# A change to a kernel

A Trainium2 kernel in Tile for eight cores. Each change is traced through the code before it is run; then its result is given, and at the end why.

## The inputs

From the reference program:

~~~python
D_MODEL = 1024
BATCH = 1
SEQ = 512
DEPTH = 1
MEM_LEN = 256
MIX_WIDTH = 768
N_BRANCHES = 3
RNN_BLOCKS = 8
RNN_BLOCK = MIX_WIDTH // RNN_BLOCKS
RNN_CONV = 4
LRU_C = 8.0
GLA_HEADS = 4
GLA_DK = MIX_WIDTH // 2 // GLA_HEADS
GLA_DV = MIX_WIDTH // GLA_HEADS
GLA_LOW_RANK = 16
GLA_NORMALIZER = 16.0
GLA_CHUNK = 64
MEM_HEADS = 4
MEM_HEAD_DIM = MIX_WIDTH // MEM_HEADS
D_FF = 3 * D_MODEL
FFN_CONV = 3
EPS = 1e-6
IN_SPLITS = (MIX_WIDTH, GLA_HEADS * GLA_DK, GLA_HEADS * GLA_DK, GLA_HEADS * GLA_DV,
             GLA_HEADS * GLA_DV, GLA_LOW_RANK, MEM_HEADS * MEM_HEAD_DIM, N_BRANCHES * D_MODEL)
N_IN = sum(IN_SPLITS)
kernel_name = "hybrid_rglru_gla_memxattn_convffn"
~~~

## The kernel

This version passes the check below. Lines that stand in the diff are not repeated here, as marked.

~~~python
import concourse.bass as bass
import concourse.tile as tile
from concourse import mybir
BF = mybir.dt.bfloat16
F32 = mybir.dt.float32
A = mybir.AluOpType
ACT = mybir.ActivationFunctionType
ALL8 = ("core_a", "core_b", "hbm")
EPS = 1e-6
ET = mybir.EngineType
NLE = "natural_log_exp_and_others"
EXPO = "exp_and_others"
GELU = "gelu_apprx_tanh_and_others"
def input_shard_spec():
    return {
        "rnn_conv_w": (None, None, ALL8),
        "rnn_conv_b": (None, ALL8),
        "rg_w_a": (None, ALL8, None, None),
        "rg_b_a": (None, ALL8, None),
        "rg_w_x": (None, ALL8, None, None),
        "rg_b_x": (None, ALL8, None),
        "rg_lambda": (None, ALL8),
        "gla_w_decay": (None, None, ("core_a", "core_b")),
        "gla_b_decay": (None, ("core_a", "core_b")),
        "gla_norm": (None, ALL8),
        "w_branch": (None, None, None, ALL8),
        "w_out": (None, None, ALL8),
        "norm_ffn": (None, ALL8),
        "w_down": (None, None, ALL8),
        "final_norm": (ALL8,),
    }
def kernel(tc, ins, outs):
    nc = tc.nc
    out = outs[0]
    x = ins["x"]
    mem = ins["mem"]
    w_in = ins["w_in"]
    w_kv = ins["w_mem_kv"]
    w_up = ins["w_up"]
    sp, act, dve, pool, pe = nc.sync, nc.scalar, nc.vector, nc.gpsimd, nc.tensor
    pid_s = sp.partition_id()
    pid_g = pool.partition_id()
    half_off = (pe.partition_id() % 2) * 256
    half2 = (dve.partition_id() % 2) * 2
    with (
        tc.sbuf_pool(name="w", bufs=1) as wp,
        tc.psum_pool(name="ps", bufs=8) as pp,
    ):
        def T(shape, dt, name, tag=None, bufs=None):
            kw = {}
            if tag:
                kw["tag"] = tag
            if bufs:
                kw["bufs"] = bufs
            return wp.tile(shape, dt, name=name, **kw)
        def PS(name):
            return pp.tile([128, 512], F32, name=name, tag="mm")
        ga = T([96, 8, 512], BF, "ga")
        gb = T([96, 8, 512], BF, "gb")
        gc = T([96, 8, 2, 256], BF, "gc")
# ... lines 61 to 67 stand in the diff
                replica_groups=[list(range(8))],
                shared_outs=[t[:] for t in recv],
                sems=len(recv),
            ) as cc,
            tc.manual_schedule(engines={ET.PE, ET.Activation, ET.DVE, ET.Pool, ET.SP}),
        ):
            sem_of = {id(t): s for t, s in zip(recv, cc.sems)}
            def gather(dst, src):
                s = sem_of[id(dst)]
                pat = "R p f -> S p R f" if len(dst.shape) == 3 else "R p a f -> S p R a f"
                inc = cc.remote_dma_broadcast_einops(dst[:], src, remote_sem=s, repeat=pat)
                cc.wait_inc(s, inc, acquire=[dst[:]])
            act.preload_act_table_set(NLE)
            ident = T([128, 128], BF, "ident")
            pool.memset(ident[:], 0.0)
            pool.affine_select(out=ident[:], in_=ident[:], compare_op=A.not_equal, fill=1.0, base=0,
                               pattern=[[-1, 128]], channel_multiplier=1)
            ones = T([128, 128], BF, "ones")
            dve.memset(ones[:], 1.0)
            cst = T([128, 4], F32, "cst")
            dve.memset(cst[:, 0:1], EPS)
            dve.memset(cst[:, 1:2], 1.0)
            dve.memset(cst[:, 2:3], 1e-30)
            dve.memset(cst[:, 3:4], -1.3862943611198906)
            c_eps, c_one, c_tiny, c_lnq = (cst[:, i:i + 1] for i in range(4))
            mhalf = T([128, 2], F32, "mhalf")
            dve.memset(mhalf[:], -0.5)
            rmask = T([96, 8, 64], F32, "rmask", tag="tR")
            dve.memset(rmask[:], 1.0)
            dve.memset(rmask[:, :, 0:1], 0.0)
            zz = T([112, 3 + 512], BF, "zz")
            dve.memset(zz[0:96, 0:3], 0.0)
            def pload(shape, dt, name, src, sub=None):
# ... lines 101 to 121 stand in the diff
            memt = T([128, 2, 1024], BF, "memt", tag="tG")
            def kcols(src, c0, n):
                return src[0, :, bass.ds(c0, n)].rearrange("(k p) n -> p k n", p=128)
            def wcols(name, src, c0, n):
                t = T([128, 8, n], BF, name)
                sp.dma_start(out=t[:], in_=kcols(src, c0, n))
                return t
            head = pid_s // 2
            other = pid_s + 1 - 2 * (pid_s % 2)
            wrd = T([128, 8, 112], BF, "wrd")
            sp.dma_start(out=wrd[:, :, 0:96], in_=kcols(w_in, pid_s * 96, 96))
            sp.dma_start(out=wrd[:, :, 96:112], in_=w_in[0, :, 3072:3088].rearrange("(k p) n -> p k n", p=128))
            for j in range(2):
                sp.dma_start(out=memt[:, j, :], in_=mem[0, j * 128:(j + 1) * 128, :])
            wqkv = T([128, 8, 384], BF, "wqkv", tag="tQ")
            for i, c0 in enumerate((head * 96 + 1152, head * 96 + 768, pid_s * 96 + 1536, other * 96 + 1536)):
                sp.dma_start(out=wqkv[:, :, i * 96:(i + 1) * 96], in_=kcols(w_in, c0, 96))
            wk, wq, wv = wqkv[:, :, 0:96], wqkv[:, :, 96:192], wqkv[:, :, 192:384]
            wg = wcols("wg", w_in, pid_s * 96 + 2304, 96)
            wkv = T([128, 8, 2, 192], BF, "wkv", tag="tW")
            for e in range(2):
                sp.dma_start(out=wkv[:, :, e, :], in_=kcols(w_kv, head * 192 + 768 * e, 192))
            wmq = wcols("wmq", w_in, head * 192 + 3088, 192)
            wgt = [wcols(f"wgt{n}", w_in, pid_s * 128 + (3856 + 1024 * n), 128) for n in range(3)]
            wb = T([96, 3, 8, 128], BF, "wb")
            for n in (0, 1, 2):
                sp.dma_start(out=wb[:, n], in_=ins["w_branch"][0, n].rearrange("(r p) d -> p r d", p=96))
            xc = T([128, 4, 128], BF, "xc")
            sp.dma_start(out=xc[:], in_=x[0, :, bass.ds(pid_s * 128, 128)].rearrange("(j p) d -> p j d", p=128))
            wo = T([128, 8, 128], BF, "wo")
            sp.dma_start(out=wo[:], in_=ins["w_out"][0].rearrange("(k p) d -> p k d", p=128))
            wu = T([128, 8, 2, 384], BF, "wu")
            for gv in range(2):
                sp.dma_start(out=wu[:, :, gv, :], in_=kcols(w_up, pid_s * 384 + 3072 * gv, 384))
            wd = T([128, 8, 3, 128], BF, "wd", tag="tW")
            sp.dma_start(out=wd[:], in_=ins["w_down"][0].rearrange("(r p j) d -> p r j d", p=128, j=3))
            junk_a = T([128, 1024], BF, "junk_a")
            junk_v = T([128, 1024], BF, "junk_v", tag="tJ")
            def stat(eng, src, j, ssq):
                if eng is act:
                    act.activation(junk_a[:], src[:, j, :], ACT.Square, accum_out=ssq[:, j:j + 1])
                else:
                    dve.scalar_tensor_tensor(junk_v[:], src[:, j, :], 1.0, src[:, j, :], A.mult, A.mult,
                                             accum_out=ssq[:, j:j + 1])
            def rstd_small(rst, ssq):
                act.activation(rst, ssq, ACT.Ln, bias=c_eps, scale=1.0 / 1024)
                act.activation(rst, rst, ACT.Exp, scale=-0.5)
            def scaled(eng, dst, src, sc):
                if eng is act:
                    act.mul(dst, src, sc)
                else:
                    dve.tensor_scalar(dst, src, sc, None, A.mult)
            hT = T([128, 8, 512], BF, "hT", tag="tB")
            ssqx = T([128, 4], F32, "ssqx")
            rstx = T([128, 4], F32, "rstx")
            ones_f = T([128, 128], F32, "ones_f")
            dve.memset(ones_f[:], 1.0)
            def warm(n):
# ... lines 180 to 186 stand in the diff
                banks = [PS(f"trx{hx}{b}") for b in range(4)]
                for jj in range(2):
                    j = 2 * hx + jj
                    for k in range(8):
                        c0 = (k % 2) * 256 + jj * 128
                        pe.matmul(banks[k // 2][:, c0:c0 + 128], xt[:, j, k * 128:(k + 1) * 128], ident[:],
                                  start=True, stop=True)
                for k in range(8):
                    scaled(act if k // 2 % 2 == 0 else dve, hT[:, k, hx * 256:(hx + 1) * 256],
                           banks[k // 2][:, (k % 2) * 256:(k % 2 + 1) * 256], nmix_f[:, k:k + 1])
            stat(act, xt, 2, ssqx)
            stat(dve, xt, 3, ssqx)
            rstd_small(rstx[:], ssqx[:])
            dgx = T([128, 4, 128], F32, "dgx", tag="dg")
            for j in range(4):
                scaled(dve if j % 2 == 0 else act, dgx[:, j, :], ident[:], rstx[:, j:j + 1])
            def mm8(ps, m, w, k0=0, k1=8):
                for k in range(k0, k1):
                    pe.matmul(ps[0:m, :], w(k), hT[:, k, :], start=(k == 0), stop=(k == 7))
            def proj_T(w, m, name):
# ... lines 207 to 212 stand in the diff
                pe.matmul(ps_bc[:, j * 128:(j + 1) * 128], ones_f[:], dgx[:, j, :], start=True, stop=True)
            rbc = T([128, 512], F32, "rbc")
            act.copy(rbc[:], ps_bc[:])
            ssqm = T([128, 2], F32, "ssqm")
            rstm = T([128, 2], F32, "rstm")
            stat(dve, memt, 0, ssqm)
            dve.tensor_tensor(zz[:, 3:515], ps_rd[0:112, :], rbc[0:112, :], A.mult)
            stat(dve, memt, 1, ssqm)
            rdiag = T([96, 4, 96], BF, "rdiag")
# ... lines 222 to 231 stand in the diff
                               pattern=[[1, 128]], channel_multiplier=-1)
            pool.memset(mask[0:64, 64:128], 0.0)
            for gv in range(2):
                pool.dma_start(out=fcw_f[:, gv], in_=ins["ffn_conv_w"][0, :, bass.ds(pid_g * 384 + 3072 * gv, 384)].rearrange("k (p j) -> p k j", j=3))
# ... lines 236 to 258 stand in the diff
            act.preload_act_table_set(EXPO)
# ... lines 260 to 269 stand in the diff
            dve.tensor_tensor(kb[:], ps_k[0:96, :], rbc[0:96, :], A.mult)
            ps_q = proj_T(lambda k: wq[:, k, :], 96, "ps_q")
            ps_ra, ps_rx = PS("ps_ra"), PS("ps_rx")
            pe.matmul(ps_ra[0:96, :], rga[:], xr[:], start=True, stop=True)
            pe.matmul(ps_rx[0:96, :], rgx[:], xr[:], start=True, stop=True)
            ep = T([96, 512], F32, "ep")
            en = T([96, 512], F32, "en", tag="tF")
            act.activation(en[:], gcum[:], ACT.Exp, scale=-1.0 / 16)
            act.activation(ep[:], gcum[:], ACT.Exp, scale=1.0 / 16)
            ke = T([96, 512], BF, "ke")
            qe = T([96, 512], BF, "qe")
            dve.tensor_tensor(ke[:], kb[:], en[:], A.mult)
            dve.scalar_tensor_tensor(qb[:], ps_q[0:96, :], 96.0 ** -0.5, rbc[0:96, :], A.mult, A.mult)
            dve.tensor_tensor(qe[:], qb[:], ep[:], A.mult)
            vt = T([128, 4, 192], BF, "vt")
            def v_step(h2):
                ps = PS(f"ps_v{h2}")
                for jj in range(2):
                    j = 2 * h2 + jj
                    for k in range(8):
                        pe.matmul(ps[:, jj * 192:(jj + 1) * 192], hT[:, k, j * 128:(j + 1) * 128],
                                  wv[:, k, :], start=(k == 0), stop=(k == 7))
# ... lines 292 to 312 stand in the diff
                for e in range(2):
                    for j in range(2):
                        pe.matmul(ps[:, e * 256 + j * 128:e * 256 + (j + 1) * 128],
                                  memt[:, j, (2 * kk + e) * 128:(2 * kk + e + 1) * 128], ident[:], start=True, stop=True)
                for e in range(2):
                    k = 2 * kk + e
                    scaled(act if kk % 2 == 0 else dve, mT[:, k, :], ps[:, e * 256:(e + 1) * 256], nmem_f[:, k:k + 1])
            ps_kt = PS("ps_kt")
            for j in range(4):
                pe.matmul(ps_kt[:, j * 96:(j + 1) * 96], ke[:, j * 128:(j + 1) * 128], ident[0:96, 0:96],
                          start=True, stop=True)
            ket = T([128, 4, 96], BF, "ket")
            dve.tensor_copy(ket[:].rearrange("p a b -> p (a b)"), ps_kt[:, 0:384])
            ps_sc = PS("ps_sc")
            for j in range(4):
                s = slice(j * 128, (j + 1) * 128)
                pe.matmul(ps_sc[:, s], ke[:, s], qe[:, s], start=True, stop=True)
            scT = T([128, 4, 128], BF, "scT")
            dve.tensor_tensor(scT[:], ps_sc[:].rearrange("p (a b) -> p a b", a=4),
                              mask[:].unsqueeze(1).to_broadcast([128, 4, 128]), A.mult)
# ... lines 333 to 359 stand in the diff
            act.activation(ta[:], ta[:], ACT.Ln, bias=c_tiny[0:96], scale=-2.0)
            dve.tensor_tensor(ta[:], ta[:], l2[:], A.subtract)
            ps_bm = PS("ps_bm")
            for j in range(2):
                pe.matmul(ps_bm[0:96, j * 128:(j + 1) * 128], ones_f[:, 0:96], dgm[:, j, :], start=True, stop=True)
            ps_mk = PS("ps_mk")
            for e in range(2):
                for k in range(8):
                    pe.matmul(ps_mk[0:96, e * 256:(e + 1) * 256], wkv[:, k, 0, e * 96:(e + 1) * 96], mT[:, k, :],
                              start=(k == 0), stop=(k == 7))
            rbm = T([96, 256], F32, "rbm")
            act.copy(rbm[:], ps_bm[0:96, 0:256])
            mkT = T([96, 2, 256], BF, "mkT")
            dve.tensor_tensor(mkT[:], ps_mk[0:96, :].rearrange("p (a b) -> p a b", a=2),
                              rbm[:].unsqueeze(1).to_broadcast([96, 2, 256]), A.mult)
            act.activation(ta[:], ta[:], ACT.Exp, bias=c_lnq[0:96], scale=0.5)
            dve.tensor_tensor(thi[:], thi[:], ta[:], A.mult)
            oa = T([96, 512], BF, "oa")
            dve.tensor_tensor_scan(oa[:], aa[:], thi[:], 0.0, A.mult, A.add)
            gather(ga, oa[:])
            po = [PS("ps_o0"), PS("ps_o1")]
            for hf in range(2):
                for j in range(4):
                    s = slice(j * 128, (j + 1) * 128)
                    pe.matmul(po[hf][0:96, s], vt[:, j, hf * 96:(hf + 1) * 96], scT[:, j, :], start=(j == 0), stop=False)
                    for c in (2 * j, 2 * j + 1):
                        if c == 0:
                            continue
                        sc = slice(c * 64, (c + 1) * 64)
                        pe.matmul(po[hf][0:96, sc], st[:, c - 1, hf * 96:(hf + 1) * 96], qe[:, sc],
                                  start=False, stop=(c == 7))
            sq = T([96, 2, 512], BF, "sq", tag="tS0")
            for hf in range(2):
                act.activation(sq[:, hf, :], po[hf][0:96, :], ACT.Square)
            mqT = T([96, 2, 256], BF, "mqT")
            ps_mq = PS("ps_mq")
            for e in range(2):
                for k in range(8):
                    pe.matmul(ps_mq[0:96, e * 256:(e + 1) * 256], wmq[:, k, e * 96:(e + 1) * 96],
                              hT[:, k, bass.ds(half_off, 256)], start=(k == 0), stop=(k == 7))
            act.copy(mqT[:].rearrange("p a b -> p (a b)"), ps_mq[0:96, :])
            rown = T([128, 4], F32, "rown")
# ... lines 402 to 409 stand in the diff
            ps_s = PS("ps_s")
            for t in range(2):
                for e in range(2):
                    pe.matmul(ps_s[:, t * 256:(t + 1) * 256], mqT[:, e, t * 128:(t + 1) * 128], mkT[:, e, :],
                              start=(e == 0), stop=(e == 1))
            mx = T([128, 2], F32, "mx")
            sm = T([128, 2], F32, "sm")
            dve.reduce_max(mx[:], ps_s[:].rearrange("p (a b) -> p a b", a=2), axis=mybir.AxisListType.X)
            dve.tensor_tensor(mx[:], mx[:], rown[:, 2:4], A.mult)
            ro = T([96, 512], F32, "ro", tag="tD")
            act.activation(ro[:], ps_ss[0:96, :], ACT.Ln, bias=c_eps[0:96], scale=1.0 / 192)
            act.activation(ro[:], ro[:], ACT.Exp, scale=-0.5)
            pr = T([128, 2, 256], F32, "pr", tag="tJ")
            prb = T([128, 2, 256], BF, "prb")
            for t in range(2):
                act.activation(pr[:, t, :], ps_s[:, t * 256:(t + 1) * 256], ACT.Exp, bias=mx[:, t:t + 1],
                               scale=rown[:, t:t + 1], accum_out=sm[:, t:t + 1])
# ... lines 427 to 432 stand in the diff
            act.preload_act_table_set(GELU)
            mv = T([128, 2, 192], BF, "mv")
            ps_mv = PS("ps_mv")
            for e in range(2):
                for k in range(8):
                    pe.matmul(ps_mv[:, e * 192:(e + 1) * 192], mT[:, k, e * 128:(e + 1) * 128], wkv[:, k, 1, :],
                              start=(k == 0), stop=(k == 7))
            for e in range(2):
                act.mul(mv[:, e, :], ps_mv[:, e * 192:(e + 1) * 192], rstm[:, e:e + 1])
            thn = T([128, 3, 512], BF, "thn", tag="tG")
            def gate_step(n):
                ps = proj_T(lambda k: wgt[n][:, k, :], 128, f"ps_gt{n}")
                zt = T([128, 512], F32, f"zt{n}", tag="kq", bufs=2)
                dve.tensor_tensor(zt[:], ps[:], rbc[:], A.mult)
                act.activation(thn[:, n, :], zt[:], ACT.Tanh, scale=0.5)
            gate_step(0)
            ps_pt = PS("ps_pt")
            for m_ in range(2):
                for t in range(2):
                    pe.matmul(ps_pt[:, m_ * 256 + t * 128:m_ * 256 + (t + 1) * 128], prb[:, t, m_ * 128:(m_ + 1) * 128],
                              ident[:], start=True, stop=True)
            pT = T([128, 2, 256], BF, "pT")
            act.copy(pT[:].rearrange("p a b -> p (a b)"), ps_pt[:])
            gate_step(1)
            ps_oc = PS("ps_oc")
            for e in range(2):
                for m_ in range(2):
                    pe.matmul(ps_oc[0:96, e * 256:(e + 1) * 256], mv[:, m_, e * 96:(e + 1) * 96], pT[:, m_, :],
                              start=(m_ == 0), stop=(m_ == 1))
            oc = T([96, 2, 256], BF, "oc")
            act.copy(oc[:].rearrange("p a b -> p (a b)"), ps_oc[0:96, :])
# ... lines 464 to 512 stand in the diff
                    dve.tensor_scalar(dg[:], ident[:], rs[:, t:t + 1], None, A.mult)
                    pe.matmul(psb[:, t * 128:(t + 1) * 128], ones[:], dg[:], start=True, stop=True)
                act.copy(rbf[:, s, :], psb[:, 0:256])
# ... lines 516 to 590 stand in the diff
~~~

## The check

Each version is built for the chip and then run in the instruction-level simulator with its race detector on. The run must end, and the outputs must be finite and agree with the reference within bounds. A version can fail by a data race, a semaphore race, a deadlock, NaN or inf, wrong values, a read of memory that it has not written, or a refusal by the build. The simulator fills memory that was never written with NaN and refuses most reads of bytes that still belong to an earlier tile. Tile gives a tile its slot at its first write; tiles of one tag take their slots in the order in which the code first writes them, while other ready work may be reordered; a deadlock over slots is found when the kernel is built.

## Change 1, to the kernel above

~~~diff
--- before.py
+++ after.py
@@ -61,7 +61,7 @@
         gm = [T([128, 8, 256], BF, f"gm{s}") for s in range(2)]
         gx = [T([128, 8, 260], BF, f"gx{s}") for s in range(2)]
         gact = [[T([128, 8, 256], BF, f"gact{s}{j}") for j in range(3)] for s in range(2)]
-        gy = [T([128, 8, 260], BF, f"gy{s}") for s in range(2)]
+        gy = [T([128, 8, 130], BF, f"gy{q}") for q in range(4)]
         recv = [ga, gb, gc, *gm, *gx, *gact[0], *gact[1], *gy]
         with (
             tc.collective(
@@ -101,21 +101,28 @@
                 t = T(shape, dt, name)
                 pool.dma_start(out=t[:] if sub is None else sub(t), in_=src)
                 return t
-            nmix_f = pload([128, 8], F32, "nmix_f", ins["norm_mix"][0].rearrange("(k p) -> p k", p=128))
+            nrow = T([16, 128], BF, "nrow")
+            act.dma_start(out=nrow[0:8, :], in_=ins["norm_mix"][0].rearrange("(k p) -> k p", p=128))
+            act.dma_start(out=nrow[8:16, :], in_=ins["mem_norm"][0].rearrange("(k p) -> k p", p=128))
+            prow = T([10, 96], BF, "prow")
+            pool.dma_start(out=prow[0:4, :], in_=ins["rnn_conv_w"][0])
+            pool.dma_start(out=prow[4:5, :], in_=ins["gla_b_decay"][:, :])
+            pool.dma_start(out=prow[5:6, :], in_=ins["rnn_conv_b"][:, :])
+            pool.dma_start(out=prow[6:7, :], in_=ins["rg_lambda"][:, :])
+            pool.dma_start(out=prow[7:8, :], in_=ins["rg_b_a"][0])
+            pool.dma_start(out=prow[8:9, :], in_=ins["rg_b_x"][0])
+            pool.dma_start(out=prow[9:10, :], in_=ins["gla_norm"][:, :])
             wdec = pload([112, 96], BF, "wdec", ins["gla_w_decay"][0], lambda t: t[96:112, :])
-            bdec_f = pload([96, 1], F32, "bdec_f", ins["gla_b_decay"][0].unsqueeze(1))
-            rcw_f = pload([96, 4], F32, "rcw_f", ins["rnn_conv_w"][0].rearrange("k c -> c k"))
-            rcb_f = pload([96, 1], F32, "rcb_f", ins["rnn_conv_b"][0].unsqueeze(1))
-            rlam_f = pload([96, 1], F32, "rlam_f", ins["rg_lambda"][0].unsqueeze(1))
             rga = pload([96, 96], BF, "rga", ins["rg_w_a"][0, 0])
             rgx = pload([96, 96], BF, "rgx", ins["rg_w_x"][0, 0])
-            rba_f = pload([96, 1], F32, "rba_f", ins["rg_b_a"][0, 0].unsqueeze(1))
-            rbx_f = pload([96, 1], F32, "rbx_f", ins["rg_b_x"][0, 0].unsqueeze(1))
-            nmem_f = pload([128, 8], F32, "nmem_f", ins["mem_norm"][0].rearrange("(k p) -> p k", p=128))
-            gln_f = pload([96, 1], F32, "gln_f", ins["gla_norm"][0].unsqueeze(1))
             nffn_f = pload([128, 1], F32, "nffn_f", ins["norm_ffn"][0].unsqueeze(1))
             fcw_f = T([128, 2, 3, 3], F32, "fcw_f")
             fcb_f = T([128, 2, 3], F32, "fcb_f")
+            par_n = T([128, 16], F32, "par_n")
+            par_c = T([96, 10], F32, "par_c")
+            nmix_f, nmem_f = par_n[:, 0:8], par_n[:, 8:16]
+            rcw_f, bdec_f, rcb_f, rlam_f, rba_f, rbx_f, gln_f = (
+                par_c[:, a:b] for a, b in ((0, 4), (4, 5), (5, 6), (6, 7), (7, 8), (8, 9), (9, 10)))
             xt = T([128, 4, 1024], BF, "xt", tag="tA")
             for j in range(4):
                 sp.dma_start(out=xt[:, j, :], in_=x[0, j * 128:(j + 1) * 128, :])
@@ -180,7 +187,11 @@
                 ps = PS("warm")
                 for _ in range(n):
                     pe.matmul(ps[:], ones[:], ones[:].unsqueeze(1).to_broadcast([128, 4, 128]), start=True, stop=True)
-            warm(6)
+            warm(3)
+            ps_par = PS("ps_par")
+            pe.matmul(ps_par[:, 0:16], nrow[:], ident[0:16, 0:16], start=True, stop=True)
+            act.copy(par_n[:], ps_par[:, 0:16])
+            warm(2)
             stat(act, xt, 0, ssqx)
             stat(dve, xt, 1, ssqx)
             for hx in range(2):
@@ -207,6 +218,10 @@
                 ps = PS(name)
                 mm8(ps, m, w)
                 return ps
+            warm(2)
+            ps_pc = PS("ps_pc")
+            pe.matmul(ps_pc[0:96, 0:10], prow[:], ident[0:10, 0:10], start=True, stop=True)
+            act.copy(par_c[:], ps_pc[0:96, 0:10])
             ps_rd = proj_T(lambda k: wrd[:, k, :], 112, "ps_rd")
             ps_bc = PS("ps_bc")
             for j in range(4):
@@ -222,10 +237,10 @@
             for k in range(4):
                 pool.tensor_scalar(rdiag[:, k, :], ident[0:96, 0:96], rcw_f[:, k:k + 1], None, A.mult)
             hb = T([96, 2], F32, "hb")
-            pool.tensor_scalar(hb[:, 0:1], rba_f[:], 0.5, None, A.mult)
-            pool.tensor_scalar(hb[:, 1:2], rbx_f[:], 0.5, None, A.mult)
+            pool.tensor_scalar(hb[:, 0:1], rba_f, 0.5, None, A.mult)
+            pool.tensor_scalar(hb[:, 1:2], rbx_f, 0.5, None, A.mult)
             gn4 = T([96, 1], F32, "gn4")
-            pool.tensor_scalar(gn4[:], gln_f[:], 0.25, None, A.mult)
+            pool.tensor_scalar(gn4[:], gln_f, 0.25, None, A.mult)
             mask = T([128, 128], BF, "mask")
             pool.memset(mask[:], 1.0)
             pool.affine_select(out=mask[:], in_=mask[:], compare_op=A.is_ge, fill=0.0, base=0,
@@ -236,23 +251,23 @@
                 pool.dma_start(out=fcb_f[:, gv, :], in_=ins["ffn_conv_b"][0, bass.ds(pid_g * 384 + 3072 * gv, 384)].rearrange("(p j) -> p j", j=3))
             fnb = pload([128, 128], F32, "fnb", ins["final_norm"][:].partition_broadcast(128))
             ps_k = PS("ps_k")
-            mm8(ps_k, 96, lambda k: wk[:, k, :], 0, 4)
+            mm8(ps_k, 96, lambda k: wk[:, k, :], 0, 6)
             ps_dec = PS("ps_dec")
             pe.matmul(ps_dec[0:96, :], wdec[96:112, :], zz[96:112, 3:515], start=True, stop=True)
             ps_xr = PS("ps_xr")
             for k in range(4):
                 pe.matmul(ps_xr[0:96, :], rdiag[:, k, :], zz[0:96, k:k + 512], start=(k == 0), stop=(k == 3))
-            mm8(ps_k, 96, lambda k: wk[:, k, :], 4, 8)
+            mm8(ps_k, 96, lambda k: wk[:, k, :], 6, 8)
             ab = T([96, 512], F32, "ab", tag="tC")
             lsm = T([96, 512], F32, "lsm", tag="tD")
             gcum = T([96, 512], F32, "gcum", tag="tE")
             kb = T([96, 512], F32, "kb", tag="kq", bufs=2)
             qb = T([96, 512], F32, "qb", tag="kq", bufs=2)
             lam = T([96, 2], F32, "lam")
-            act.activation(lam[:, 0:1], rlam_f[:], ACT.Abs)
+            act.activation(lam[:, 0:1], rlam_f, ACT.Abs)
             act.activation(lam[:, 0:1], lam[:, 0:1], ACT.Exp, scale=-1.0)
             act.activation(lam[:, 0:1], lam[:, 0:1], ACT.Ln, bias=c_one[0:96])
-            act.activation(ab[:], ps_dec[0:96, :], ACT.Abs, bias=bdec_f[:])
+            act.activation(ab[:], ps_dec[0:96, :], ACT.Abs, bias=bdec_f)
             act.activation(ab[:], ab[:], ACT.Exp, scale=-1.0)
             act.activation(ab[:], ab[:], ACT.Ln, bias=c_one[0:96])
             rstd_small(rstm[:], ssqm[:])
@@ -260,10 +275,10 @@
             dgm = T([128, 2, 128], F32, "dgm", tag="dg")
             for j in range(2):
                 pool.tensor_scalar(dgm[:, j, :], ident[:], rstm[:, j:j + 1], None, A.mult)
-            dve.tensor_scalar(lsm[:], ps_dec[0:96, :], bdec_f[:], 0.0, A.add, A.min)
+            dve.tensor_scalar(lsm[:], ps_dec[0:96, :], bdec_f, 0.0, A.add, A.min)
             xr = T([96, 512], BF, "xr")
-            dve.tensor_scalar(xr[:], ps_xr[0:96, :], rcb_f[:], None, A.add)
-            dve.tensor_scalar(lam[:, 1:2], rlam_f[:], 0.0, 4.0, A.min, A.mult)
+            dve.tensor_scalar(xr[:], ps_xr[0:96, :], rcb_f, None, A.add)
+            dve.tensor_scalar(lam[:, 1:2], rlam_f, 0.0, 4.0, A.min, A.mult)
             dve.scalar_tensor_tensor(lam[:, 1:2], lam[:, 0:1], -4.0, lam[:, 1:2], A.mult, A.add)
             dve.tensor_tensor(lsm[:], lsm[:], ab[:], A.subtract)
             dve.tensor_tensor_scan(gcum[:], rmask[:].rearrange("p a b -> p (a b)"), lsm[:], 0.0, A.mult, A.add)
@@ -292,21 +307,20 @@
                 for jj in range(2):
                     j = 2 * h2 + jj
                     act.mul(vt[:, j, :], ps[:, jj * 192:(jj + 1) * 192], rstx[:, j:j + 1])
-            thr = T([96, 512], F32, "thr")
+            thr = T([96, 512], F32, "thr", tag="tU")
             thi = T([96, 512], F32, "thi")
             aa = T([96, 512], F32, "aa", tag="tF")
-            ta = T([96, 512], F32, "ta")
+            ta = T([96, 512], F32, "ta", tag="tV")
             act.activation(thr[:], ps_ra[0:96, :], ACT.Tanh, bias=hb[:, 0:1], scale=0.5)
             act.activation(thi[:], ps_rx[0:96, :], ACT.Tanh, bias=hb[:, 1:2], scale=0.5)
             pool.tensor_scalar(thi[:], thi[:], 1.0, None, A.add)
             pool.tensor_tensor(thi[:], thi[:], xr[:], A.mult)
             v_step(0)
             v_step(1)
-            fdiag = T([128, 2, 3, 3, 128], BF, "fdiag", tag="tQ")
+            fdiag = T([128, 2, 3, 128], BF, "fdiag", tag="tQ")
             for gv in range(2):
-                for j in range(3):
-                    for k in range(3):
-                        pool.tensor_scalar(fdiag[:, gv, j, k, :], ident[:], fcw_f[:, gv, k, j:j + 1], None, A.mult)
+                for k in range(3):
+                    pool.tensor_scalar(fdiag[:, gv, k, :], ident[:], fcw_f[:, gv, k, 2:3], None, A.mult)
             mT = T([128, 8, 256], BF, "mT", tag="tM")
             for kk in range(4):
                 ps = PS(f"trm{kk}")
@@ -333,27 +347,29 @@
             act.activation(ta[:], thr[:], ACT.Tanh, bias=lam[:, 1:2], scale=lam[:, 1:2])
             st = T([96, 7, 192], BF, "st", tag="tS1")
             tst = [None]
-            def kv_step(c):
-                j, r = c // 2, (c % 2) * 64
-                pk = PS(f"ps_kv{c}")
-                pe.matmul(pk[0:96, 0:192], ket[r:r + 64, j, :], vt[r:r + 64, j, :], start=True, stop=True)
+            pks = []
+            for c2 in range(4):
+                pk = PS(f"ps_kv{c2}")
+                for c in range(2 * c2, min(2 * c2 + 2, 7)):
+                    r = (c % 2) * 64
+                    pe.matmul(pk[0:96, (c % 2) * 192:(c % 2 + 1) * 192], ket[r:r + 64, c2, :], vt[r:r + 64, c2, :],
+                              start=True, stop=True)
+                    pks.append(pk[0:96, (c % 2) * 192:(c % 2 + 1) * 192])
+            ps_g = proj_T(lambda k: wg[:, k, :], 96, "ps_g")
+            for c in range(7):
                 tn = T([96, 192], F32, f"tst{c}", tag="tst", bufs=3)
                 if c == 0:
-                    dve.tensor_copy(tn[:], pk[0:96, 0:192])
+                    dve.tensor_copy(tn[:], pks[c])
                 else:
-                    dve.scalar_tensor_tensor(tn[:], tst[0][:], ep[:, c * 64 - 1:c * 64], pk[0:96, 0:192], A.mult, A.add)
+                    dve.scalar_tensor_tensor(tn[:], tst[0][:], ep[:, c * 64 - 1:c * 64], pks[c], A.mult, A.add)
                 act.mul(st[:, c, :], tn[:], ep[:, c * 64 + 63:c * 64 + 64])
                 tst[0] = tn
-            ps_g = PS("ps_g")
-            for k in range(8):
-                mm8(ps_g, 96, lambda k: wg[:, k, :], k, k + 1)
-                if k < 7:
-                    kv_step(k)
             act.activation(aa[:], thr[:], ACT.Exp, bias=lam[:, 1:2], scale=lam[:, 1:2])
             zg = T([96, 512], F32, "zg", tag="kq", bufs=2)
             thg = T([96, 512], F32, "thg", tag="tE")
             dve.tensor_tensor(zg[:], ps_g[0:96, :], rbc[0:96, :], A.mult)
             act.activation(thg[:], zg[:], ACT.Tanh, scale=0.5)
+            dve.scalar_tensor_tensor(thg[:], thg[:], 1.0, zg[:], A.add, A.mult)
             l2 = T([96, 512], F32, "l2", tag="tC")
             act.preload_act_table_set(NLE)
             act.activation(l2[:], ta[:], ACT.Ln, bias=c_one[0:96], scale=-1.0)
@@ -402,8 +418,6 @@
             SC = 192.0 ** -0.5
             dve.tensor_scalar(rown[:, 0:2], rstx[:, bass.ds(half2, 2)], SC, None, A.mult)
             dve.tensor_scalar(rown[:, 2:4], rown[:, 0:2], -1.0, None, A.mult)
-            dve.scalar_tensor_tensor(thg[:], thg[:], 1.0, zg[:], A.add, A.mult)
-            dve.scalar_tensor_tensor(thg[:], po[0][0:96, :], gn4[:], thg[:], A.mult, A.mult)
             ps_ss = PS("ps_ss")
             for hf in range(2):
                 pe.matmul(ps_ss[0:96, :], ones[0:96, 0:96], sq[:, hf, :], start=(hf == 0), stop=(hf == 1))
@@ -427,6 +441,7 @@
             dve.reciprocal(sm[:], sm[:])
             for t in range(2):
                 dve.tensor_scalar(prb[:, t, :], pr[:, t, :], sm[:, t:t + 1], 0.5, A.mult, A.mult)
+            dve.scalar_tensor_tensor(thg[:], po[0][0:96, :], gn4[:], thg[:], A.mult, A.mult)
             ob = T([96, 512], BF, "ob")
             dve.tensor_tensor(ob[:], thg[:], ro[:], A.mult)
             gather(gb, ob[:])
@@ -464,49 +479,49 @@
             gather(gc, oc[:])
             gate_step(2)
             mg = [T([128, 256], BF, f"mg{s}") for s in range(2)]
-            def proj_step(s):
+            tms = [T([128, 3, 256], BF, f"tm{s}", tag=f"tS{s}") for s in range(2)]
+            def proj_step(s, n):
                 tl = slice(s * 256, (s + 1) * 256)
-                tm = T([128, 3, 256], BF, f"tm{s}", tag=f"tS{s}")
-                for n, g in ((0, ga), (1, gb), (2, gc)):
-                    ps = PS(f"ps_p{s}{n}")
-                    for r in range(8):
-                        rhs = gc[:, 2 * (r // 2) + s, r % 2, :] if n == 2 else g[:, r, tl]
-                        pe.matmul(ps[:, 0:256], wb[:, n, r, :], rhs, start=(r == 0), stop=(r == 7))
-                    dve.scalar_tensor_tensor(tm[:, n, :], thn[:, n, tl], 1.0, ps[:, 0:256], A.add, A.mult)
-                    if n == 1:
-                        dve.tensor_tensor(tm[:, 0, :], tm[:, 0, :], tm[:, 1, :], A.add)
-                dve.tensor_tensor(mg[s][:], tm[:, 0, :], tm[:, 2, :], A.add)
-                gather(gm[s], mg[s][:])
+                tm = tms[s]
+                ps = PS(f"ps_p{s}{n}")
+                for r in range(8):
+                    rhs = gc[:, 2 * (r // 2) + s, r % 2, :] if n == 2 else (ga, gb)[n][:, r, tl]
+                    pe.matmul(ps[:, 0:256], wb[:, n, r, :], rhs, start=(r == 0), stop=(r == 7))
+                dve.scalar_tensor_tensor(tm[:, n, :], thn[:, n, tl], 1.0, ps[:, 0:256], A.add, A.mult)
+                if n == 1:
+                    dve.tensor_tensor(tm[:, 0, :], tm[:, 0, :], tm[:, 1, :], A.add)
+                if n == 2:
+                    dve.tensor_tensor(mg[s][:], tm[:, 0, :], tm[:, 2, :], A.add)
+                    gather(gm[s], mg[s][:])
             def put_hilo(dst, v):
-                dve.tensor_copy(dst[:, 256:258], v)
-                dve.tensor_tensor(dst[:, 258:260], v, dst[:, 256:258], A.subtract)
+                n = v.shape[-1]
+                dve.tensor_copy(dst[:, 0:n], v)
+                dve.tensor_tensor(dst[:, n:2 * n], v, dst[:, 0:n], A.subtract)
             x2b = [T([128, 256], BF, f"x2b{s}") for s in range(2)]
-            def wout_step(s):
+            xs = [T([128, 260], BF, f"xs{s}") for s in range(2)]
+            sqx = [T([128, 256], BF, f"sqx{s}") for s in range(2)]
+            def wout_mm(s):
                 ps = PS(f"ps_wo{s}")
                 for t in range(2):
                     pe.matmul(ps[:, t * 128:(t + 1) * 128], xc[:, 2 * s + t, :], ident[:], start=(t == 0), stop=False)
                 for k in range(8):
                     pe.matmul(ps[:, 0:256], wo[:, k, :], gm[s][:, k, :], start=False, stop=(k == 7))
-                xs = T([128, 260], BF, f"xs{s}")
-                sqx = T([128, 256], BF, f"sqx{s}")
-                act.activation(sqx[:], ps[:, 0:256], ACT.Square)
-                dve.tensor_scalar(xs[:, 0:256], ps[:, 0:256], nffn_f[:], None, A.mult)
+                act.activation(sqx[s][:], ps[:, 0:256], ACT.Square)
+                dve.tensor_scalar(xs[s][:, 0:256], ps[:, 0:256], nffn_f[:], None, A.mult)
                 act.copy(x2b[s][:], ps[:, 0:256])
+            def wout_st(s):
                 pst = PS(f"ps_st{s}")
                 for t in range(2):
-                    pe.matmul(pst[:, t:t + 1], sqx[:, t * 128:(t + 1) * 128], ones[:, 0:1], start=True, stop=True)
-                put_hilo(xs, pst[:, 0:2])
-                gather(gx[s], xs[:])
-            def rstd_of(g, name):
-                tot = T([128, 2], F32, name)
-                dve.reduce_sum(tot[:], g[:, :, 256:260].rearrange("p r (h t) -> p t r h", h=2),
-                               axis=mybir.AxisListType.XY)
-                dve.tensor_scalar(tot[:], tot[:], 1.0 / 1024, EPS, A.mult, A.add)
-                pool.tensor_tensor(tot[:], tot[:], mhalf[:], A.pow)
-                return tot
+                    pe.matmul(pst[:, t:t + 1], sqx[s][:, t * 128:(t + 1) * 128], ones[:, 0:1], start=True, stop=True)
+                put_hilo(xs[s][:, 256:260], pst[:, 0:2])
+                gather(gx[s], xs[s][:])
             rbf = T([128, 2, 256], F32, "rbf", tag="tR")
             def rbf_step(s):
-                rs = rstd_of(gx[s], f"rs2{s}")
+                rs = T([128, 2], F32, f"rs2{s}")
+                dve.reduce_sum(rs[:], gx[s][:, :, 256:260].rearrange("p r (h t) -> p t r h", h=2),
+                               axis=mybir.AxisListType.XY)
+                dve.tensor_scalar(rs[:], rs[:], 1.0 / 1024, EPS, A.mult, A.add)
+                pool.tensor_tensor(rs[:], rs[:], mhalf[:], A.pow)
                 psb = PS(f"ps_bc{s}")
                 for t in range(2):
                     dg = T([128, 128], BF, f"dgf{s}{t}", tag="dgf", bufs=2)
@@ -516,75 +531,97 @@
             ub = T([128, 2, 3, 2 + 512], BF, "ub", tag="tA")
             dve.memset(ub[:, :, :, 0:2], 0.0)
             def up_mm(s, j):
-                r = []
+                ps = PS(f"ps_u{s}{j}")
                 for gv in range(2):
-                    ps = PS(f"ps_u{s}{j}{gv}")
                     for k in range(8):
-                        pe.matmul(ps[:, 0:256], wu[:, k, gv, j::3], gx[s][:, k, 0:256], start=(k == 0), stop=(k == 7))
-                    r.append(ps)
-                return r
-            def up_ev(s, j, pss):
-                for gv in range(2):
-                    dve.tensor_tensor(ub[:, gv, j, 2 + 256 * s:258 + 256 * s], pss[gv][:, 0:256], rbf[:, s, :], A.mult)
+                        pe.matmul(ps[:, gv * 256:(gv + 1) * 256], wu[:, k, gv, j::3], gx[s][:, k, 0:256],
+                                  start=(k == 0), stop=(k == 7))
+                return ps
+            def up_ev(s, j, ps):
+                dve.tensor_tensor(ub[:, :, j, 2 + 256 * s:258 + 256 * s], ps[:].rearrange("p (a b) -> p a b", a=2),
+                                  rbf[:, s, :].unsqueeze(1).to_broadcast([128, 2, 256]), A.mult)
             def up_conv(s, j):
-                pc = []
-                for gv in range(2):
-                    pcv = PS(f"ps_c{s}{j}{gv}")
-                    for k in range(3):
-                        pe.matmul(pcv[:, 0:256], fdiag[:, gv, j, k, :], ub[:, gv, j, 256 * s + k:256 * s + k + 256],
-                                  start=(k == 0), stop=(k == 2))
-                    pc.append(pcv)
                 gl = T([128, 256], BF, f"gl{s}{j}", tag="gl", bufs=3)
-                act.activation(gl[:], pc[0][:, 0:256], ACT.Gelu_apprx_tanh, bias=fcb_f[:, 0, j:j + 1])
                 av = T([128, 256], BF, f"av{s}{j}", tag="av", bufs=3)
-                dve.scalar_tensor_tensor(av[:], pc[1][:, 0:256], fcb_f[:, 1, j:j + 1], gl[:], A.add, A.mult)
+                def u(gv, k):
+                    return ub[:, gv, j, 256 * s + k:256 * s + k + 256]
+                if j == 2:
+                    pc = [PS(f"ps_c{s}{j}{gv}") for gv in range(2)]
+                    for gv in range(2):
+                        for k in range(3):
+                            pe.matmul(pc[gv][:, 0:256], fdiag[:, gv, k, :], u(gv, k), start=(k == 0), stop=(k == 2))
+                    act.activation(gl[:], pc[0][:, 0:256], ACT.Gelu_apprx_tanh, bias=fcb_f[:, 0, j:j + 1])
+                    dve.scalar_tensor_tensor(av[:], pc[1][:, 0:256], fcb_f[:, 1, j:j + 1], gl[:], A.add, A.mult)
+                else:
+                    cvt = T([128, 2, 256], F32, f"cv{s}{j}", tag=("tU", "tV")[j])
+                    cv = [cvt[:, gv, :] for gv in range(2)]
+                    for gv in range(2):
+                        act.activation(cv[gv], u(gv, 2), ACT.Identity, bias=fcb_f[:, gv, j:j + 1],
+                                       scale=fcw_f[:, gv, 2, j:j + 1])
+                        for k in (1, 0):
+                            dve.scalar_tensor_tensor(cv[gv], u(gv, k), fcw_f[:, gv, k, j:j + 1], cv[gv], A.mult, A.add)
+                    act.activation(gl[:], cv[0], ACT.Gelu_apprx_tanh)
+                    dve.tensor_tensor(av[:], cv[1], gl[:], A.mult)
                 gather(gact[s][j], av[:])
-            def down_step(s):
-                psd = PS(f"ps_d{s}")
-                ys = T([128, 260], BF, f"ys{s}")
-                yq = T([128, 2], F32, f"yq{s}")
+            yq = T([128, 4], F32, "yq")
+            ys = [T([128, 130], BF, f"ys{q}") for q in range(4)]
+            def down_mm(s):
+                psd = [PS(f"ps_d{s}{t}") for t in range(2)]
                 for t in range(2):
-                    tl = slice(t * 128, (t + 1) * 128)
-                    pe.matmul(psd[:, tl], x2b[s][:, tl], ident[:], start=(t == 0), stop=False)
+                    pe.matmul(psd[t][:, 0:128], x2b[s][:, t * 128:(t + 1) * 128], ident[:], start=True, stop=False)
                 for j in range(3):
                     for t in range(2):
-                        tl = slice(t * 128, (t + 1) * 128)
                         for r in range(8):
-                            pe.matmul(psd[:, tl], gact[s][j][:, r, tl], wd[:, r, j, :], start=False,
-                                      stop=(j == 2 and t == 1 and r == 7))
+                            pe.matmul(psd[t][:, 0:128], gact[s][j][:, r, t * 128:(t + 1) * 128], wd[:, r, j, :], start=False,
+                                      stop=(j == 2 and r == 7))
                 for t in range(2):
-                    tl = slice(t * 128, (t + 1) * 128)
-                    act.activation(junk_a[:, 0:128], psd[:, tl], ACT.Square, accum_out=yq[:, t:t + 1])
-                    dve.tensor_tensor(ys[:, tl], psd[:, tl], fnb[:], A.mult)
-                put_hilo(ys, yq[:])
-                gather(gy[s], ys[:])
+                    q = 2 * s + t
+                    act.activation(junk_a[:, 0:128], psd[t][:, 0:128], ACT.Square, accum_out=yq[:, q:q + 1])
+                    dve.tensor_tensor(ys[q][:, 0:128], psd[t][:, 0:128], fnb[:], A.mult)
+                    put_hilo(ys[q][:, 128:130], yq[:, q:q + 1])
+                    gather(gy[q], ys[q][:])
             ot4 = T([128, 4, 8, 128], BF, "ot4", tag="tB")
-            def out_step(s):
-                rs = rstd_of(gy[s], f"rsf{s}")
-                for t in range(2):
-                    ot = ot4[:, 2 * s + t]
-                    r0 = s * 256 + t * 128
-                    if t == 0:
-                        dve.tensor_scalar(ot, gy[s][:, :, 0:128], rs[:, 0:1], None, A.mult)
-                    else:
-                        act.mul(ot, gy[s][:, :, 128:256], rs[:, 1:2])
-                    (sp if t == 0 else act).dma_start(out=out[0, r0:r0 + 128, :], in_=ot.rearrange("p r d -> p (r d)"))
-            proj_step(0)
-            proj_step(1)
-            wout_step(0)
-            wout_step(1)
-            pend = None
-            for s in range(2):
-                for j in range(3):
-                    pss = up_mm(s, j)
-                    if j == 0:
-                        rbf_step(s)
-                    up_ev(s, j, pss)
-                    if pend is not None:
-                        up_conv(*pend)
-                    pend = (s, j)
-            up_conv(*pend)
-            down_step(0)
-            down_step(1)
+            rsf = T([128, 4], F32, "rsf")
+            def out_step(q):
+                r = rsf[:, q:q + 1]
+                dve.reduce_sum(r, gy[q][:, :, 128:130], axis=mybir.AxisListType.XY)
+                act.activation(r, r, ACT.Ln, bias=c_eps, scale=1.0 / 1024)
+                act.activation(r, r, ACT.Exp, scale=-0.5)
+                dve.tensor_scalar(ot4[:, q], gy[q][:, :, 0:128], r, None, A.mult)
+                sp.dma_start(out=out[0, q * 128:(q + 1) * 128, :], in_=ot4[:, q].rearrange("p r d -> p (r d)"))
+            for n in range(3):
+                proj_step(0, n)
+            proj_step(1, 0)
+            proj_step(1, 1)
+            wout_mm(0)
+            proj_step(1, 2)
+            wout_st(0)
+            pss = up_mm(0, 0)
+            rbf_step(0)
+            up_ev(0, 0, pss)
+            wout_mm(1)
+            up_conv(0, 0)
+            pss = up_mm(0, 1)
+            wout_st(1)
+            up_ev(0, 1, pss)
+            up_conv(0, 1)
+            pss = up_mm(0, 2)
+            up_ev(0, 2, pss)
+            pss = up_mm(1, 0)
+            up_conv(0, 2)
+            rbf_step(1)
+            up_ev(1, 0, pss)
+            up_conv(1, 0)
+            pss = up_mm(1, 1)
+            up_ev(1, 1, pss)
+            up_conv(1, 1)
+            pss = up_mm(1, 2)
+            up_ev(1, 2, pss)
+            up_conv(1, 2)
+            act.preload_act_table_set(NLE)
+            down_mm(0)
             out_step(0)
             out_step(1)
+            down_mm(1)
+            out_step(2)
+            out_step(3)
~~~

### Trace

1. The diff, in order.
 - `gy`: two [128, 8, 260] tiles become four [128, 8, 130] tiles. `recv` grows from 3+2+2+6+2 = 15 to 17, and `sems=len(recv)` follows it.
 - Parameter loads: rows into `nrow` [16,128] and `prow` [10,96], with targets `par_n` and `par_c`.
 - `warm(6)` becomes 3 plus 2 around the transposing matmul `ps_par`, and another `warm(2)` stands before the transposing matmul `ps_pc`.
 - Views such as `rba_f` lose their `[:]`.
 - `ps_k` is split 6+2 instead of 4+4.
 - `thr` and `ta` take tags tU and tV; `fdiag` shrinks to one `j`.
 - The kv chain: seven banks become four, `ps_kv0..3`, the first three shared by two chunks each, and `ps_g` follows them.
 - `thg` operations move.
 - The tail is split into `proj_step(s, n)`, `wout_mm`/`wout_st`, one-bank `up_mm`, a two-path `up_conv`, `down_mm` and `out_step(q)`.

2. Do the row loads fill every row read? `nrow[0:8]` and `nrow[8:16]` cover 16 rows. `prow` receives 0:4, then 4, 5, 6, 7, 8 and 9, so ten rows. `rg_b_a` sharded is [1,1,96], and index 0 gives [1,96]; `gla_b_decay` is 384/4 = 96 wide. The views `(0, 4), (4, 5), ...` match that row order. The ACT queue cannot cast, so `nrow` in BF needs bf16 sources; the dtype of `norm_mix` is not printed, though `x` and `w_in` already go uncast into BF tiles through SP. No fault is shown.

3. Transposes: `pe.matmul(ps_par[:, 0:16], nrow[:], ident[0:16, 0:16], ...)` has K=16, M=128, N=16, and out[p, r] = nrow[r, p]. For `ps_pc`, K=10 and M=96. `act.copy(par_n[:], ps_par[:, 0:16])` precedes the scaled copies that read `nmix_f`, and `act.copy(par_c[:], ...)` precedes the `rdiag` loop and `lam`. Writers stand ahead of every reader printed.

4. `ps_k` with 6+2: `start=(k == 0)` and `stop=(k == 7)` still fall once each, in the group's own bank. `ps_dec` and `ps_xr` have banks of their own, so their `start` clears nothing of `ps_k`. Closed.

5. The kv loop by hand. For c2=0, `pk = PS("ps_kv0")`, one 2 KiB bank.
 - c=0: r=0, operands `ket[0:64, 0, :]` and `vt[0:64, 0, :]`, output pk[0:96, 0:192].
 - c=1: r=64, operands `ket[64:128, 0, :]` and `vt[64:128, 0, :]`, output pk[0:96, 192:384].
 - c2=1 and c2=2 repeat with c=2,3 and c=4,5. c2=3 has `min(8, 7)`, so only c=6 with r=0.
 Columns are disjoint and end at 384 of 512.

6. Does the second `start=True` destroy the first result? It clears written bits for the bank, not data, and the c=0 matmul is a complete group with nothing added later. The values are safe from that.

7. Are the two writes in one bank allowed to overlap in time? With K=64, the operands' start partitions 0 and 64 put the matmuls in different row groups of the array. Both write the same bank, partitions 0 to 95, hence the same three quadrants. The Trainium skill's PSUM page says that different row tiles may not access one bank at the same time, that software must order them, and that such a pair raises the collision error or gives wrong sums. 192 fp32 columns is far above its four-column threshold for the error.

8. Which line might order them? On PE the c=1 matmul directly follows c=0: no instruction between, no wait, the same producers `ket` and `vt`. The bank tracker gives two TensorE instructions queue order only, which is explicitly not enough across row tiles. The tensor engine page says matmuls start and complete in program order, but packed row tiles start about 4 ns apart and run concurrently, while 192 columns take at least 80 ns. Queue order therefore does not separate their writes.

9. What stood there before? `kv_step(c)` took `PS(f"ps_kv{c}")`, a fresh bank per c, and eight `mm8` steps of `ps_g` stood between the calls. Each row half wrote its own live tile, with one full-row matmul between neighbours. The rewrite removes both the separate bank and the matmul between. Three pairs are exposed: (0,1), (2,3), (4,5). This is a finding.

10. Slots around it: `ps_kv0..3` and `ps_g` are five live banks. Earlier `ps_kt` and `ps_sc` are released by DVE copies placed before the chain, so eight are enough. The DVE chain reads `pks[c]` only after PE has written it; `tst` with three slots holds the previous and current tile. There is no deadlock here.

11. `thg`: `(thg + 1) * zg` now follows the Tanh directly, and the product with `po[0]` comes after `prb`. `po[0]` holds its bank longer; live banks are then about po0, po1, `ps_mq`, `ps_ss`, `ps_s`, and DVE's wait is on PE's `ps_s` matmuls and ACT's softmax, neither of which needs `ob`. It closes.

12. Tags tU and tV: `thr` [96,512] F32 and `cvt` [128,2,256] F32 both take 2048 bytes per partition. The last reader of `thr` is the Exp into `aa` and that of `ta` is the `thi` product, both far before `cv00` and `cv01`. `fdiag` is used only for j=2, matching `fcw_f[:, gv, k, 2:3]`.

13. Convolution by ACT and DVE: tap 2 with bias first, then taps 1 and 0, read `ub[..., 256*s + k : +256]`. For s=0, columns 0:2 are memset; for s=1, k=0, columns 256 and 257 come from `up_ev(0, j)`, issued before. The j<2 bias is already in `cv`, so `tensor_tensor(av, cv[1], gl)` is complete. Sound.

14. `up_mm` puts two sequential groups in one bank, all with K=128, one row tile. `down_mm` gives each t its own bank, so its two open groups do not clear each other. `out_step` reads columns 128:130 of `gy[q]`, which `put_hilo(ys[q][:, 128:130], ...)` fills with n=1. Ln and Exp follow the NLE preload.

15. Weighing: the tail and the parameter transposes trace clean apart from the unseen source dtype. The kv rewrite places row tiles 0 and 64 back to back in one bank and quadrants with nothing sufficient to order them. That is expected on every schedule, since the code order on PE makes them neighbours. The forecast is a PSUM bank conflict reported between the c=0 and c=1 matmuls of `ps_kv0`.

Verdict before the run: it fails with a data race (chance of passing: 13 in 100).

### Result

The version failed with a data race.

~~~text
concourse.bass_interp.WorkerRaceCondition: Worker process crashed during simulation: 1 (exit code 1), 2 (exit code 1), 3 (exit code 1), 4 (exit code 1), 5 (exit code 1), 6 (exit code 1), 7 (exit code 1), 8 (exit code 1)
Worker 1 raised bass_rust.PsumBankConflict: PSUM bank conflict (core 0): PE WRITE(ps_kv0_509) and the earlier PE WRITE(ps_kv0_509) both use PSUM bank 5, partitions 0-31, and nothing orders them: the earlier instruction is PE instruction #262 and engine PE is only synchronized with PE instructions through #252. PSUM collision: two Tensor Engine matmuls from different row tiles (stationary operands at SBUF partitions 0 and 64, tiling mode 64x128) write the same PSUM bank quadrant (partitions 0-95 and 0-95) without ordering. The PE array runs different row tiles of one tiling mode concurrently; o [cut]
Prior Instruction I-510 :  PE Matmult wait:S[Activation_88]>=31 out=[dt.float32@ps_kv0_509_set:[[512, 96], [1, 192]]] in=[dt.bfloat16@vt_410_set:[[768, 64], [1, 192]], dt.bfloat16@ket_498_set:[[384, 64], [1, 96]]] start_tensor_calc=True stop_tensor_calc=True tile_size=(64, 128) tile_position=(0, 0) ldweights=False  layer=timed_kernel
Current Instruction I-511 :  PE Matmult out=[dt.float32@ps_kv0_509_set+192:[[512, 96], [1, 192]]] in=[dt.bfloat16@vt_410_set+49152:[[768, 64], [1, 192]], dt.bfloat16@ket_498_set+24576:[[384, 64], [1, 96]]] start_tensor_calc=True stop_tensor_calc=True tile_size=(64, 128) tile_position=(64, 0) ldweights=False  update:S[PE_88]+=2 layer=timed_kernel
Prior Instruction Traceback:
File "kernel.py", line 355, in kernel
pe.matmul(pk[0:96, (c % 2) * 192:(c % 2 + 1) * 192], ket[r:r + 64, c2, :], vt[r:r + 64, c2, :],
~~~

## Trying a fix

Steps 5 to 9 found this. I-510 is chunk c=0 at tile_position (0, 0), I-511 is c=1 at (64, 0); both write ps_kv0, bank 5, partitions 0-95. Each bank needs a single row tile, so chunks are paired by parity, keeping four banks.

~~~diff
--- before.py
+++ after.py
@@ -348,12 +348,13 @@
             st = T([96, 7, 192], BF, "st", tag="tS1")
             tst = [None]
-            pks = []
+            pks = {}
             for c2 in range(4):
                 pk = PS(f"ps_kv{c2}")
-                for c in range(2 * c2, min(2 * c2 + 2, 7)):
-                    r = (c % 2) * 64
-                    pe.matmul(pk[0:96, (c % 2) * 192:(c % 2 + 1) * 192], ket[r:r + 64, c2, :], vt[r:r + 64, c2, :],
-                              start=True, stop=True)
-                    pks.append(pk[0:96, (c % 2) * 192:(c % 2 + 1) * 192])
+                r = (c2 % 2) * 64
+                b = 4 * (c2 // 2) + c2 % 2
+                for c in range(b, min(b + 3, 7), 2):
+                    j = c // 2
+                    pks[c] = pk[0:96, (j % 2) * 192:(j % 2 + 1) * 192]
+                    pe.matmul(pks[c], ket[r:r + 64, j, :], vt[r:r + 64, j, :], start=True, stop=True)
             ps_g = proj_T(lambda k: wg[:, k, :], 96, "ps_g")
             for c in range(7):
~~~

The banks now hold chunks (0,2), (1,3), (4,6) and (5), so every bank sees one row tile and queue order suffices. Columns stay disjoint, each group is complete before the next start, and the chain still reads chunks 0 to 6 by key. Four banks plus ps_g is unchanged, so slots should hold. The remaining risk is the rewritten tail, which the first run may never have reached: a race or wrong values there could still show. Chance of passing: 82 in 100.

The patched version passed the check.

The run confirms that no conflict is reported any more and that the tail passes as changed; the patched version was not run on a chip. The patch cures the fault and keeps four banks for the seven chunks; three of them are shared and the fourth holds only chunk 5. "Each bank needs a single row tile" is too strong: a wait that orders the two matmuls would also do. The first DVE copy now waits for chunk 2's matmul, which shares its bank, as it would have waited for chunk 1's in change 1; either is the second matmul issued. No other printed place needs it.

## Why change 1 failed

The deciding rule stands in the message and in the Trainium skill's PSUM page: different row tiles may not write one bank quadrant at the same time, and software must order them. Disjoint columns do not help.

Before the change each chunk had a live bank of its own, and that protected these lines. On a chip the same page reports the collision error for such writes at four or more fp32 columns.

The trace in hindsight. The forecast was right, by the right cause. Steps 7 and 8 decided it.

Recounted: `recv` 15 to 17, three exposed pairs, columns ending at 384, and 2048 bytes for `thr` and `cvt` all hold. One count in step 9 is off: it puts eight `mm8` steps between the `kv_step` calls, but seven calls leave six gaps, so six steps stood between them, one before the first call and one after the last. The finding does not turn on it. The pairs (2,3) and (4,5) were never reported, since the run stopped at the first.

Step 2 left the source dtype of `norm_mix` open. The patched version keeps those lines, so the check accepts them; what steps 10 to 14 trace likewise passed the check there. Step 11 put its count of live banks as "about".

To carry over. When matmuls with K below 128 are packed into one PSUM bank, check the start partition of each stationary operand: different row tiles of one tiling mode writing the same bank quadrant need more than PE queue order, even with disjoint columns.
